# A change to a kernel

A Trainium2 kernel in raw Bass. Each change is traced through the code before it is run; then its result is given, and at the end why.

## The inputs

From the reference program:

~~~python
D_MODEL = 1024
BATCH = 1
SEQ = 256
DEPTH = 2
HEAD_DIM = 64
ATTN_WIDTH = D_MODEL // 2
ATTN_HEADS = ATTN_WIDTH // HEAD_DIM
KV_HEADS = 2
GROUP = ATTN_HEADS // KV_HEADS
IDX_HEADS = 16
IDX_DIM = 64
INDEX_TOPK = 256
Q_BLOCK = 128
CONV_WIDTH = D_MODEL // 4
CONV_KERNEL = 31
POOL_WIDTH = D_MODEL // 4
POOL_GROUPS = 4
POOL_GROUP_DIM = POOL_WIDTH // POOL_GROUPS
POOL_WINDOWS = (2, 4, 8, 16)
POOL_PAD = max(POOL_WINDOWS)
MIX_WIDTH = ATTN_WIDTH + CONV_WIDTH + POOL_WIDTH
D_FF = 4 * D_MODEL
PLE_DIM = 256
ROPE_THETA = 500000.0
ROPE_DIM = HEAD_DIM // 4
MAX_POS_OFFSET = 1024
NORM_EPS = 1e-6
LN_EPS = 1e-5
IN_SIZES = (
    ATTN_WIDTH,
    KV_HEADS * HEAD_DIM,
    KV_HEADS * HEAD_DIM,
    IDX_HEADS * IDX_DIM,
    IDX_DIM,
    IDX_HEADS,
    2 * CONV_WIDTH,
    POOL_WIDTH,
)
IN_WIDTH = int(sum(IN_SIZES))
IN_SPLITS = [int(v) for v in np.cumsum(IN_SIZES)[:-1]]
CHUNK = 64
EPS = 1e-6
LRU_WIDTH = D_MODEL
LRU_BLOCKS = 16
LRU_CONV = 4
LRU_C = 8.0
def setup_inputs(seed=0):
    out = dict(first_inputs(seed))
    for name, value in second_inputs(seed + 1).items():
        if name != "x":
            out[name + "_2"] = value
    return out
def setup_inputs(seed=0):
    import zlib
    import numpy as np
    out = dict(_drawn_inputs(seed))
    spreads = {}
    factors = {'conv_ln_b': 3.102,
     'ffn1_pre_g_2': 5.729,
     'ffn1_post_g_2': 8.0,
     'mix_pre_g_2': 2.745,
     'lru_conv_b_2': 5.661,
     'lru_b_a_2': 64.0,
     'lru_b_x_2': 64.0,
     'mix_post_g_2': 5.007,
     'ffn2_pre_g_2': 7.332,
     'ffn2_post_g_2': 26.484}
    for name, (base, spread) in spreads.items():
        noise = np.random.default_rng([zlib.crc32(name.encode()), seed]).standard_normal(out[name].shape)
        drawn = base * np.exp(spread * noise) if base else spread * noise
        out[name] = __import__('jax').numpy.asarray(drawn.astype(out[name].dtype))
    for name, factor in factors.items():
        out[name] = (out[name] * factor).astype(out[name].dtype)
    return out
~~~

## The kernel

This version passes the check below. Parts that the changes do not touch are left out, as marked.

~~~python
import math
from collections import Counter
import numpy as np
P = 128
S = 256
D = 1024
# ... lines 7 to 14 stand in the diff
FFN2_TILES = FFN2 // P
EPS = 1e-6
# ... lines 17 to 33 left out
OFF = -1.0e30
# ... lines 35 to 42 stand in the diff
        seq += [("down", j), ("up", j + 7)]
# ... lines 44 to 51 stand in the diff
    seq += [("xa", 0), ("v", 4), ("v", 5), ("xa", 1), ("v", 6), ("v", 7), ("xa", 2), ("xa", 3)]
    for j in range(4):
        seq += [("q", j), ("k", j)]
# ... lines 55 to 58 left out
    for gate, prod in (("ga", "lru"), ("gc", "sco")):
        for f in range(2):
            seq += [(gate, 2 * f), (gate, 2 * f + 1), (prod, 2 * f), (prod, 2 * f + 1)]
# ... lines 62 to 68 stand in the diff
class Count:
    def __init__(self, sem):
        self.sem, self.n = sem, 0
class Line:
    def __init__(self, eng, own):
        self.eng, self.own, self.latest = eng, own, None
    def do(self, ins, count=None, by=1):
        count = count or self.own
        ins.then_inc(count.sem, by)
        count.n += by
        self.latest = count
        return count.n
    def settle(self):
        if self.latest is not None:
            self.eng.wait_ge(self.latest.sem, self.latest.n)
class Bank:
    def __init__(self):
        self.free = None
    def take(self, pe, sem, value):
        if self.free is not None:
            pe.wait_ge(*self.free)
        self.free = (sem, value)
def build(nc, a, out):
# ... lines 92 to 94 left out
    f32, f32r, i32 = mybir.dt.float32, mybir.dt.float32r, mybir.dt.int32
# ... lines 96 to 102 stand in the diff
                at = place[0]
                place[0] += -(-int(np.prod(shape[1:])) * 4 // 32) * 32
                assert place[0] <= 229344, (name, place[0])
            assert at + int(np.prod(shape[1:])) * 4 <= 229344, name
            return nc.alloc_sbuf_tensor_at(name, shape, dtype, offset=at)
        UNIT = S * 4
        raw = sb("raw", 0, shape=[P, RAW, CHUNK])
        whi = sb("whi", 0, f32r, shape=[P, RING, CHUNK])
        wlo = sb("wlo", 0, f32r, shape=[P, RING, CHUNK])
        H = sb("H", 0, shape=[P, 2, D])
        xhl = sb("xhl", 0, f32r, shape=[P, KT, 2, S])
        xhi, xlo = xhl[:, :, 0, :], xhl[:, :, 1, :]
        R0 = place[0]
        bhl = sb("bhl", 0, f32r, shape=[P, 2, 32, S])
        bhi, blo = bhl[:, 0, :, :], bhl[:, 1, :, :]
        def unit(n):
            return R0 + n * UNIT
        FH = sb("FH", 0, at=unit(48), shape=[P, 4, 512])
# ... lines 121 to 140 left out
        ident = cst[:, 0:P]
# ... lines 142 to 180 left out
        junk1 = sb("junk1", 0, at=unit(20), shape=[P, 512])
        ang, turns, posf, ysin, ycos = (sb(n, 1, at=unit(56 + k)) for k, n in
# ... lines 183 to 189 stand in the diff
        Rg = sb("Rg", 8, at=unit(8))
        V = sb("V", 0, at=unit(16), shape=[P, 2, 2048])
# ... lines 192 to 198 left out
        XN2 = sb("XN2", 0, at=unit(22), shape=[P, D])
        junk2 = sb("junk2", 0, at=unit(26), shape=[P, 512])
# ... lines 201 to 214 stand in the diff
        def wide(t, u=0, n=8):
# ... lines 216 to 220 left out
        def quad(t):
            return t.rearrange("p (a n) -> p a n", n=P)
        def fcol(fb):
            return slice(fb * 512, (fb + 1) * 512)
        def cols(t):
            return slice(t * P, (t + 1) * P)
        def s1(L, name, j=0):
            return L * B1["end"] + B1[name] + j
        def s2(L, name, j=0):
            return LAYERS * B1["end"] + L * B2["end"] + AT2[name, j]
        def acc_bank(t, fb):
# ... lines 232 to 234 left out
            def nxt(name, by=1):
                seen[name] += by
                eng.wait_ge(sem[name], seen[name])
            nxt.seen = seen
            return nxt
        with nc.Block() as block:
            @block.sync
# ... lines 242 to 253 stand in the diff
                    for n in range(first, end):
                        k = PIECES * L + n
                        if n >= TAP_RING:
                            sp.wait_ge(sem["tap_used"], k - TAP_RING + 1)
                        sp.dma_start(tapw[n % TAP_RING][:, :, :].rearrange("p a n -> p (a n)"),
                                     a["taps"][k * P:(k + 1) * P, :]).then_inc(sem[f"tap_in{n % TAP_RING}"], 16)
                def load_par1(L):
                    sp.dma_start(par1[:, :], a["par1"][L * P:(L + 1) * P, :]).then_inc(sem["par_in"], 16)
                    sp.dma_start(PT[:, :, :].rearrange("p a n -> p (a n)"),
                                 a["p"][L * P:(L + 1) * P, :]).then_inc(sem["p_in"], 16)
                sp.dma_start(H[:, 0, :], a["x"][0:P, :]).then_inc(sem["x_in0"], 16)
                load_gain(1, 0)
                sp.dma_start(cst[:, 0:P], a["consts"][:, 0:P]).then_inc(sem["cst_in"], 16)
                load(0)
                sp.wait_ge(sem["g_in1"], 16)
                sp.dma_start(H[:, 1, :], a["x"][P:2 * P, :]).then_inc(sem["x_in1"], 16)
                sp.wait_ge(sem["w_in0"], 16)
                load(1)
                sp.dma_start(cst[:, K["freqs"]:], a["consts"][:, K["freqs"]:]).then_inc(sem["pos_in"], 16)
                sp.dma_start(pos1[:, :], a["pos1"]).then_inc(sem["pos_in"], 16)
                load(2)
                sp.dma_start(cst[:, P:K["freqs"]], a["consts"][:, P:K["freqs"]]).then_inc(sem["cst2_in"], 16)
                for L in range(LAYERS):
                    for s in range(s1(L, "inp"), s1(L, "end")):
# ... lines 278 to 281 left out
                        if s == 7:
                            load_gain(0, 1)
                            sp.dma_start(posi[:, :], a["pos2"]).then_inc(sem["posi_in"], 16)
                        if s == s1(L, "inp", 9):
                            sp.wait_ge(sem["xn_ready"], 8 * L + 4)
# ... lines 287 to 292 left out
                                sp.wait_ge(sem["split_free"], s1(L - 1, "ple") + 1)
# ... lines 294 to 300 left out
                            sp.wait_ge(sem["xn_ready"], 8 * L + 8)
# ... lines 302 to 314 left out
                            sp.wait_ge(sem["split_free"], s1(LAYERS - 1, "ple") + 1)
                            sp.dma_start(par2[:, 0:P2["end"]], a["par2"][L * P:(L + 1) * P, :]).then_inc(sem["par_in"], 16)
                            sp.wait_ge(sem["xn_ready"], 20 + 12 * L)
# ... lines 318 to 321 left out
                            sp.wait_ge(sem["xn_ready"], 24 + 12 * L)
# ... lines 323 to 330 left out
                                sp.wait_ge(sem["xn_ready"], 28 + 12 * L)
# ... lines 332 to 337 left out
                        sp.dma_start(out[:, t, fcol(fb)], H[:, t, fcol(fb)]).then_inc(sem["out_done"], 16)
                sp.wait_ge(sem["out_done"], 64)
            @block.gpsimd
            def _(pool):
# ... lines 342 to 362 left out
                for L in range(LAYERS):
                    if L:
                        pool.wait_ge(sem["split_free"], s1(L - 1, "ple") + 1)
# ... lines 366 to 369 left out
                    if L == 0:
                        pool.wait_ge(sem["cst2_in"], 16)
# ... lines 372 to 394 left out
                        post(t)
# ... lines 396 to 404 stand in the diff
                    for hd in range(RET_HEADS):
                        nxt("oq", 2)
# ... lines 407 to 417 left out
            def _(act):
                line = Line(act, Count(sem["act_own"]))
# ... lines 420 to 426 stand in the diff
                        n = at[0]
                        s, k = divmod(n, 2)
# ... lines 429 to 436 stand in the diff
                def sq_y(t, bank, last, junk, scale=1.0 / 32):
# ... lines 438 to 473 left out
                act.wait_ge(sem["x_in0"], 16)
# ... lines 475 to 478 left out
                act.wait_ge(sem["x_in1"], 16)
# ... lines 480 to 595 left out
                            act.wait_ge(sem["par_in"], 16 * (L + 1))
# ... lines 597 to 629 left out
                            act.wait_ge(sem["fa"], 2 * L + b + 1)
# ... lines 631 to 683 left out
                for L in range(LAYERS):
                    def ffn(name):
                        s0, m = s2(L, name + "first"), FFN_AT[L, name]
                        for n, (kind, j) in enumerate(ffn2_order()):
                            s = s0 + n
                            if kind == "first":
                                if j == 0:
                                    act.wait_ge(sem["fa"], 2 * m + 1)
                                    do(act.activation(tS[:, 0, :], ub[:, 0, :], ACT.Silu), counts["fg"])
                                    prep(s0 + 4)
                                elif j == 1:
                                    used(s0 + 1)
                                    do(act.activation(tS[:, 1, :], ub[:, 1, :], ACT.Silu), counts["fg"])
                                    prep(s0 + 5)
                                elif j == 3:
                                    first_hi(((0, 0),))
                            elif kind == "up":
                                used(s)
                                do(act.activation(units(tS[:, j % 2, :]), ub[:, 2 * (j % 2):2 * (j % 2) + 2, 0:S],
                                                  ACT.Copy), counts["a_out"])
                                prep(s + 3)
                                nxt("us")
                                do(act.activation(tS[:, j % 2, 0:S], tX[:, j % 2, 0:S], ACT.Silu), counts["act_out"])
                                nxt("hx")
# ... lines 708 to 720 stand in the diff
                                prep(end + 2)
                            sq_y(t, acc_bank, end, junk2, scale)
# ... lines 723 to 770 left out
                    act.wait_ge(sem["par_in"], 16 * (LAYERS + L + 1))
# ... lines 772 to 855 left out
            def _(dve):
                line = Line(dve, Count(sem["dve_own"]))
                do, settle, nxt = line.do, line.settle, waiter(dve)
# ... lines 859 to 865 stand in the diff
                    while at[0] <= 2 * min(upto, TOTAL - 1) + half_:
# ... lines 867 to 875 stand in the diff
                    gains_seen[slot] += 1
                    dve.wait_ge(sem[f"g_in{slot}"], 16 * gains_seen[slot])
# ... lines 878 to 928 left out
                    do(dve.tensor_scalar(yc, pf, -1.0, math.pi / 2, ALU.mult, ALU.add), counts["sin_in"])
# ... lines 930 to 939 left out
                    dve.wait_ge(sem["posi_in"], 16)
# ... lines 941 to 944 left out
                dve.wait_ge(sem["x_in0"], 16)
# ... lines 946 to 949 left out
                dve.wait_ge(sem["x_in1"], 16)
# ... lines 951 to 953 left out
                dve.wait_ge(sem["pos_in"], 32)
                angles_by_token()
                lo(3)
                for L in range(LAYERS):
                    s0 = s1(L, "inp")
                    dve.wait_ge(sem["cst2_in"], 16)
# ... lines 960 to 972 left out
                            dve.wait_ge(sem["sin_ready"], 1)
# ... lines 974 to 987 left out
                    def gated(t):
# ... lines 989 to 993 left out
                    def split(hi_, lo_, src, count):
                        settle()
                        do(dve.tensor_copy(hi_, src))
                        settle()
                        do(dve.tensor_tensor(lo_, src, hi_.bitcast(f32), ALU.subtract), counts[count])
# ... lines 999 to 1019 left out
                    dve.wait_ge(sem["pads_ready"], L + 1)
# ... lines 1021 to 1076 left out
                    dve.wait_ge(sem["par_in"], 16 * (L + 1))
# ... lines 1078 to 1088 left out
                    do(dve.tensor_scalar(cvar[:, :], acc[:, 3, 0:2], LN_EPS, None, ALU.add), counts["var_ready"])
# ... lines 1090 to 1117 left out
                        do(dve.tensor_tensor(x, x, x, ALU.mult), counts["fp"])
# ... lines 1119 to 1147 left out
                                dve.wait_ge(sem["p_in"], 16 * (L + 1))
# ... lines 1149 to 1183 left out
                dve.wait_ge(sem["sin_ready"], 2)
                do(dve.tensor_copy(trig2[:, 2, :], trig2[:, 0, :]))
                for L in range(LAYERS):
                    def softplus():
# ... lines 1188 to 1202 left out
                        do(dve.scalar_tensor_tensor(s_, s_, 1.0, t_, ALU.add, ALU.mult))
                        settle()
# ... lines 1205 to 1210 stand in the diff
                            nxt("fg")
                            if t:
                                used(s0 + 3)
                            else:
                                dve.wait_ge(sem["fa"], 2 * m + 2)
                            do(dve.tensor_tensor(FH[:, t, :], tS[:, t, :], ub[:, 2 + t, :], ALU.mult), counts["fp"])
                        for n, (kind, j) in enumerate(ffn2_order()):
# ... lines 1218 to 1225 left out
                            elif kind == "up":
# ... lines 1227 to 1233 left out
                                nxt("hh")
                                do(dve.tensor_tensor(blo[:, j, :], x, bhi[:, j, :].bitcast(f32), ALU.subtract),
# ... lines 1236 to 1243 stand in the diff
                                    do(dve.tensor_scalar(small[:, 0, :], lam, -1.0, 0.0, ALU.mult, ALU.max))
                                    do(dve.scalar_tensor_tensor(small[:, 1, :], lam, -1.0, lam, ALU.mult, ALU.max),
# ... lines 1246 to 1252 stand in the diff
                                lo(end + 2)
                            post(t, acc_bank)
# ... lines 1255 to 1261 left out
                    def sums(j, slot, dst, count):
# ... lines 1263 to 1266 left out
                    def decayed(hd):
                        nxt("sc2")
                        dve.wait_ge(sem["decay_in"], 16 * (L + 1))
# ... lines 1270 to 1304 left out
                    dve.wait_ge(sem["par_in"], 16 * (LAYERS + L + 1))
                    lo(sv + 5)
                    for n, (kind, j) in enumerate(mix_order()):
# ... lines 1308 to 1314 left out
                        lo(s + 3)
# ... lines 1316 to 1322 stand in the diff
                                for f in (2 * j, 2 * j + 1):
# ... lines 1324 to 1332 left out
                        elif kind in ("q", "k"):
                            dst, slot = (q2, 0) if kind == "q" else (k2, 1)
# ... lines 1335 to 1343 left out
                            if (kind, j) == ("k", 1):
                                dve.wait_ge(sem["sigs"], 8 * (L + 1))
                                settle()
                                do(dve.tensor_tensor(wide(Ig), wide(Ig), wide(Cg), ALU.mult))
                            elif (kind, j) == ("k", 2):
                                dve.wait_ge(sem["exd"], 3 * (L + 1))
# ... lines 1350 to 1420 left out
            def _(pe):
                nxt = waiter(pe)
                due = Counter()
                A_, U_ = [Bank() for _ in range(4)], [Bank() for _ in range(4)]
# ... lines 1425 to 1432 left out
                def arrive(s, k):
                    if arrived[0] < 2 * s + k + 1:
                        arrived[0] = 2 * s + k + 1
                        pe.wait_ge(sem["w_lo"], arrived[0])
                def give(last, event="split_free"):
                    last.then_inc(sem[event], 1)
# ... lines 1439 to 1441 left out
                def wide_tile(o, x_h, x_l, s, c0, first, last, width=512):
                    w_h, w_l = (w[:, s % RING, c0:c0 + width] for w in (whi, wlo))
                    pe.matmul(o, x_h, w_h, start=first, stop=False, skip_group_check=True)
                    pe.matmul(o, x_h, w_l, start=False, stop=False, skip_group_check=True)
                    return pe.matmul(o, x_l, w_h, start=False, stop=last, skip_group_check=True)
# ... lines 1447 to 1466 left out
                def columns(s0, n, fresh, unit_of, banks, t, ready=None, ends=0, free=True):
                    for c in range(n):
                        s = s0 + c
                        order = [(k, fb) for k in range(2) for fb in range(2)]
                        if c == n - 1 and ends:
                            order = [(k, fb) for fb in range(2) for k in range(2)]
# ... lines 1473 to 1484 left out
                def turn(t, bank, source, event):
                    for fb in range(2):
                        nxt(event)
                        fill(A_[bank(t, fb)], "x_ready")
                        for q in range(4):
                            last = pe.transpose(acc[:, bank(t, fb), q * P:(q + 1) * P],
                                                source[:, fb * 512 + q * P:fb * 512 + (q + 1) * P], ident)
                        give(last, "tr_done")
                def tail(s0, unit_of, bank, turned, ready=None, fresh=True, first=None, early=2):
                    def sums(t, fb):
# ... lines 1495 to 1510 left out
                def halves(s0, bank_of, take, turned, done):
                    for t in range(2):
                        for i in range(4):
# ... lines 1514 to 1522 left out
                                give(last)
# ... lines 1524 to 1530 stand in the diff
                        if gated and b == 0:
                            fill(U_[t], "fg")
                        else:
                            fill(U_[2 * b + t], "fp")
                    def turn_first(b, t):
                        pe.wait_ge(sem["fp"], fp0 + (t if gated else 2 * t + b) + 1)
                        A_[2 * b + t].take(pe, sem["hid"], hid0 + (2 * t + 1 if gated else 3 * t + b + 1))
                        for q in range(4):
                            last = pe.transpose(acc[:, 2 * b + t, q * P:(q + 1) * P],
                                                FH[:, 2 * b + t, q * P:(q + 1) * P], ident)
                        give(last, "tr_done")
                    halves(s0, lambda b, t: ub[:, 2 * b + t, :], take, turned0, "fa")
                    for n, (kind, j) in enumerate(order[:tail_at]):
                        s = s0 + n
                        if kind == "first":
                            if j == 3:
                                for b in range(1 if gated else 2):
                                    turn_first(b, 0)
                        elif kind == "up":
                            pair(s, j % 2, event)
# ... lines 1551 to 1556 stand in the diff
                                arrive(s, k)
                                u = 2 * j + k
                                for t in range(2):
                                    for fb in range(2):
                                        if (j, k) == (0, 0):
                                            fill(A_[acc_bank(t, fb)], "y_free")
                                        last = wide_tile(acc[:, acc_bank(t, fb), :], bhi[:, u, cols(t)], blo[:, u, cols(t)],
                                                         s, k * D + fb * 512, (j, k) == (0, 0), False)
                            give(last)
                    j0 = order[tail_at][1]
                    tail(s0 + tail_at, lambda i: 2 * j0 + i, acc_bank, turned1,
                         ready=lambda i: pe.wait_ge(sem["hid"], hid0 + hid_of(j0 + i // 2, event)), fresh=False)
# ... lines 1569 to 1575 stand in the diff
                        u = u0 + k0 + k
                        ins = wide_tile(bank, xh[:, u, cols(t)], xl[:, u, cols(t)], s, k * 512,
                                        first and k == 0, last and k == 3, width)
                    return ins
                pe.wait_ge(sem["cst_in"], 16)
                turn(0, acc_bank, XN1, "xn_ready")
                hid0 = 0
                for L in range(LAYERS):
# ... lines 1584 to 1634 left out
                    def pool_in(f):
# ... lines 1636 to 1733 left out
                                pe.wait_ge(sem["yc_ready"], 2 * L + g // 2 + 1)
# ... lines 1735 to 1760 left out
                    pe.wait_ge(sem["par_in"], 16 * (L + 1))
# ... lines 1762 to 1793 left out
                    def made(i):
# ... lines 1795 to 1804 left out
                    for t in range(2):
                        due["pd"] += 1
                        for fb in range(2):
                            U_[2 * t + fb].take(pe, sem["pd"], due["pd"])
# ... lines 1809 to 1827 left out
                                give(last, "half_done")
# ... lines 1829 to 1837 stand in the diff
                        due["sigs"] += 2
                        for place_ in A_[0:2]:
                            place_.take(pe, sem["sigs"], due["sigs"])
# ... lines 1841 to 1896 left out
                    for n, (kind, j) in enumerate(mix_order()):
# ... lines 1898 to 1906 left out
                        elif kind in ("q", "k"):
                            slot = 0 if kind == "q" else 1
# ... lines 1909 to 1942 left out
                        elif kind == "lru":
                            pe.wait_ge(sem["hid"], hid_y)
                            block_of(s, j, 1, "md", bhi, blo, 16)
                        elif kind == "sco":
                            pe.wait_ge(sem["hid"], hid_s)
# ... lines 1948 to 1954 left out
                            pe.wait_ge(sem["mx"], 4 * L + 4)
# ... lines 1956 to 1964 stand in the diff
    t = np.arange(P)
# ... lines 1966 to 1975 left out
        f, lo = n // 2, 64 * (n % 2)
# ... lines 1977 to 1998 left out
def block_chunks(m):
    k, n = m.shape
    return m.reshape(k // 512, 4, P, n // 512, 512).transpose(3, 0, 2, 1, 4).reshape(-1, P, CHUNK)
def twice(v):
    v = v.reshape(GROUPS, 64, -1).transpose(1, 0, 2).reshape(64, -1)
    return np.concatenate([v, v], axis=0)
# ... lines 2005 to 2015 left out
def both_gates(w_a, w_x):
    out = np.zeros((P, 8, 2, 64), np.float32)
    for f in range(8):
        out[0:64, f, 0], out[0:64, f, 1] = w_a[2 * f], w_x[2 * f]
# ... lines 2020 to 2026 stand in the diff
    for l in range(LAYERS):
        wl = v["w_in"][l]
# ... lines 2029 to 2046 left out
    for l in range(LAYERS):
        parts = {}
        for n in ("1", "2"):
            wl = v[f"ffn{n}_w_in_2"][l]
# ... lines 2051 to 2056 stand in the diff
        ga, gb, gc = np.split(gates, 3, axis=1)
        thirds = np.stack([z.reshape(D, 4, 256) for z in (sc, sh, sb)], axis=2).reshape(D, 3072)
# ... lines 2059 to 2088 left out
def kernel(**inputs):
    import concourse.bacc as bacc
# ... lines 2091 to 2097 stand in the diff
    build(nc, drams, out)
    r = run_bass_kernel_spmd(nc, [{f"in_{n}": z for n, z in arrays.items()}], core_ids=[0])
    return unpack(np.asarray(r.results[0]["out_h"]))
~~~

## The check

Each version is built for the chip and then run in the instruction-level simulator with its race detector on. The run must end, and the outputs must be finite and agree with the reference within bounds. A version can fail by a data race, a semaphore race, a deadlock, NaN or inf, wrong values, a read of memory that it has not written, or a refusal by the build. The simulator fills memory that was never written with NaN and refuses most reads of bytes that still belong to an earlier tile.

## Change 1, to the kernel above

~~~diff
--- before.py
+++ after.py
@@ -7,8 +7,9 @@
 KT = D // P
 LAYERS = 2
 RING = 4
-RAW = 2
+RAW = 4
 CHUNK = 2048
+SCRATCH = 1024
 HALF = CHUNK // 2
 FFN1 = 4096
 FFN2 = 2816
@@ -35,8 +36,16 @@
 UP1, DOWN1 = FFN1 // 256, FFN1 // 256
 N1 = dict(inp=11, out=4, ffn=UP1 + DOWN1, ple=1, gate=4)
 B1 = dict(inp=0, out=11, ffn=15, ple=47, gate=48, end=52)
-B2 = dict(f1=0, v=33, end=142, f2=109)
 OUT_ORDER = (0, 1, 6, 7, 2, 3, 4, 5)
+PRODUCTS = ("b11", "t1", "t3", "t2", "b22", "b21", "t4")
+QUARTERS = ("b11", "b12", "b22", "b21")
+QUARTER_AT = dict(b11=0, b21=1, b12=2, b22=3)
+LIES_IN = dict(b11="b11", t1="b11", t3="b12", t2="b11", b22="b22", b21="b21", t4="b11")
+DONE_WITH = dict(b11="t4", b12="t3", b22="b22", b21="b21")
+SUMS_AFTER = dict(b11=(("t1", "b12", "b11"), ("t3", "b22", "b12")), t1=(("t2", "b22", "b11"),), t2=(("t4", "b21", "b11"),))
+SUM_ORDER = ("t1", "t3", "t2", "t4")
+X_SUMS = dict(t1=0, t2=1, t3=2, b22=3)
+X_SUM_ORDER = (0, 1, 3, 2)
 def ffn1_order():
     seq = [("first", j) for j in range(4)] + [("up", 4), ("up", 5), ("up", 6)]
     for j in range(9):
@@ -44,8 +53,9 @@
     return seq + [("down", j) for j in range(9, 16)]
 def ffn2_order():
     seq = [("first", j) for j in range(4)] + [("up", j) for j in range(4, 10)]
+    seq += [("st", n) for n in range(len(PRODUCTS))] + [("up", 14), ("up", 15)]
     for j in range(6):
-        seq += [("down", j), ("up", 10 + 2 * j), ("up", 11 + 2 * j)]
+        seq += [("down", j), ("up", 16 + j)]
     return seq + [("down", j) for j in range(6, 11)]
 def mix_order():
     seq = [("v", j) for j in range(4)]
@@ -62,7 +72,46 @@
     return seq + [("mix", j) for j in range(4)]
 ORDER2 = [("f1" + n, j) for n, j in ffn2_order()] + mix_order() + [("f2" + n, j) for n, j in ffn2_order()]
 AT2 = {key: n for n, key in enumerate(ORDER2)}
+B2 = dict(end=len(ORDER2))
 FFN_AT = {(0, "f1"): 2, (0, "f2"): 3, (1, "f1"): 4, (1, "f2"): 5}
+FFN2_OPS = len(ffn2_order())
+def places():
+    free, came = [-1] * RAW, [0] * RAW
+    lies, loads, chunk, made = [], [], 0, 0
+    quarter = {}
+    def load(until):
+        nonlocal chunk
+        slot = min(range(RAW), key=lambda n: free[n])
+        loads.append((chunk, slot, free[slot]))
+        chunk += 1
+        came[slot] += 1
+        free[slot] = until
+        return slot, came[slot]
+    for s, key in enumerate([("", 0)] * (LAYERS * B1["end"]) + ORDER2 * LAYERS):
+        if not key[0].endswith("st"):
+            lies.append((*load(s), None))
+            continue
+        n, name = key[1], PRODUCTS[key[1]]
+        if n < len(QUARTERS):
+            q = QUARTERS[n]
+            quarter[q] = load(s - n + PRODUCTS.index(DONE_WITH[q]))
+        else:
+            loads.append(None)
+        slot, count = quarter[LIES_IN[name]]
+        if name[0] == "b":
+            lies.append((slot, count, None))
+        else:
+            lies.append((slot, 0, made + SUM_ORDER.index(name)))
+        if n == len(PRODUCTS) - 1:
+            made += len(SUM_ORDER)
+    return lies, loads
+LIES, LOADS = places()
+def quarters_of(s0):
+    got = {q: LOADS[s0 + n][1] for n, q in enumerate(QUARTERS)}
+    nth = {q: sum(1 for x in LOADS[:s0 + n + 1] if x and x[1] == got[q]) for n, q in enumerate(QUARTERS)}
+    return got, nth
+UNITS_AT = [s for s, key in enumerate([("", 0)] * (LAYERS * B1["end"]) + ORDER2 * LAYERS)
+            if key[0].endswith("st") and key[1] == 0]
 P1 = dict(conv_b=0, ln_g=4, ln_b=8, pool_scale=12, conv_pw=14, pool_w=1038, end=1294)
 P2 = dict(conv_w=0, conv_b=32, b_a=40, b_x=48, lam=56, sc_w=64, w_ax=88, end=1112, place=1624)
 K = dict(ident=0, tri=128, rcount=256, freqs=768, freq=776, end=778)
@@ -96,7 +145,7 @@
     ACT, ALU, AX = mybir.ActivationFunctionType, mybir.AluOpType, mybir.AxisListType
     TOTAL = LAYERS * (B1["end"] + B2["end"])
     with ExitStack() as ctx:
-        place = [16640]
+        place = [SCRATCH + 256]
         def sb(name, units, dtype=f32, at=None, shape=None):
             shape = shape or [P, units, S]
             if at is None:
@@ -183,7 +232,11 @@
                                         enumerate(("ang", "turns", "posf", "ysin", "ycos")))
         place[0] = free_at
         par2 = sb("par2", 0, shape=[P, P2["place"]])
+        XA_AT = place[0]
         XA = sb("XA", 0, shape=[P, 8, 3 + S])
+        UB = sb("UB", 0, at=XA_AT, shape=[P, 4, 512])
+        sxh = sb("sxh", 0, f32r, at=unit(24), shape=[P, 16, P])
+        sxl = sb("sxl", 0, f32r, at=unit(56), shape=[P, 16, P])
         DEC = sb("DEC", 0, at=free_at + P2["w_ax"] * 4, shape=[P, RET_HEADS * RSPAN])
         SM = cst[:, K["rcount"]:K["rcount"] + RSPAN]
         Ag = sb("Ag", 8, at=unit(0))
@@ -201,14 +254,14 @@
         acc = ctx.enter_context(nc.psum_tensor("acc", [P, 4, 512], f32))
         ub = ctx.enter_context(nc.psum_tensor("ub", [P, 4, 512], f32))
         rb = acc[:, 3, S:S + PAIRS]
-        names = ("x_in0 x_in1 cst_in cst2_in pos_in posi_in par_in p_in decay_in g_in0 g_in1 w_in0 w_in1 w_in2 w_in3 out_done w_hi w_lo split_free "
+        names = ("x_in0 x_in1 cst_in cst2_in pos_in posi_in par_in p_in decay_in g_in0 g_in1 w_in0 w_in1 w_in2 w_in3 w_in4 w_in5 w_in6 w_in7 out_done w_hi w_lo split_free "
                  "act_own dve_own pool_own ssy ssh ry rh y_free h_ready xn_ready tr_done xh x_ready half_done pd us "
                  "a_out hx hh hid sg_ready act_out in_free qk_ready cd_ready xz za zr zt ze scaled ah dots_done relu_ready relu_used "
                  "scores_done masked_out sm_ready exp_ready pt_done pt_ready pv_done tap_in0 tap_in1 tap_in2 tap_in3 tap_used "
                  "spare_ready cz yt_done yc_ready c_ready mean_done ha_ready sq_ready stat_done var_ready rstd_ready spread_ready rb_ready sig_ready "
                  "pool_in pool_out pads_ready aux_ready prod_ready sin_in sin_ready p_ready gates_done root_in "
                  "root_ready coef_ready has xs sd md sigs exd va oq ro sm2 pv2 rp rph rx sc2 mh mx mixed par_free "
-                 "va_done fa fg fp fr").split()
+                 "va_done fa fg fp fr summed s_sum s_hi s_ready st_act st_dve st_g st_fh").split()
         sem = {n: ctx.enter_context(nc.semaphore(n)) for n in names}
         def two(t, u):
             return t[:, u:u + 2, :].rearrange("p a n -> p (a n)")
@@ -242,12 +295,15 @@
             def _(sp):
                 done = Counter()
                 def load(s, parts=(0, 1)):
+                    if LOADS[s] is None:
+                        return
+                    chunk, slot, until = LOADS[s]
                     for k in parts:
-                        n, c = 2 * s + k, slice(k * HALF, (k + 1) * HALF)
-                        if s >= RAW:
-                            sp.wait_ge(sem["w_lo"], n - 2 * RAW + 1)
-                        sp.dma_start(raw[:, s % RAW, c], a["w"][s * P:(s + 1) * P, c]).then_inc(
-                            sem[f"w_in{n % (2 * RAW)}"], 16)
+                        c = slice(k * HALF, (k + 1) * HALF)
+                        if until >= 0:
+                            sp.wait_ge(sem["w_lo"], 2 * until + k + 1)
+                        sp.dma_start(raw[:, slot, c], a["w"][chunk * P:(chunk + 1) * P, c]).then_inc(
+                            sem[f"w_in{2 * slot + k}"], 16)
                 def load_gain(slot, row):
                     sp.dma_start(gain[:, slot, :], a["gains"][row * P:(row + 1) * P, :]).then_inc(sem[f"g_in{slot}"], 16)
                 def load_taps(L, first, end):
@@ -396,9 +452,8 @@
                     for t in range(2):
                         pre(t)
                 for L in range(LAYERS):
-                    if L == 0:
-                        pool.wait_ge(sem["split_free"], s1(LAYERS - 1, "ple") + 1)
-                        do(pool.memset(XA[:, :, 0:3], 0.0), counts["pads_ready"])
+                    pool.wait_ge(sem["st_fh"], 4 * L + 2)
+                    do(pool.memset(XA[:, :, 0:3], 0.0), counts["pads_ready"])
                     for t in range(2):
                         post(t, 4 * EPS)
                         pre(t)
@@ -420,7 +475,7 @@
                 do, settle, nxt = line.do, line.settle, waiter(act)
                 counts = {n: Count(sem[n]) for n in (
                     "fr fg w_hi ssy ssh xh a_out hh sg_ready act_out relu_ready exp_ready pt_ready c_ready za ze ah "
-                    "yc_ready pool_in sq_ready sig_ready sin_ready root_ready oq rph mh va sigs exd").split()}
+                    "yc_ready pool_in sq_ready sig_ready sin_ready root_ready oq rph mh va sigs exd s_hi st_act st_g").split()}
                 at = [0]
                 def prep(upto, half_=1):
                     while at[0] <= 2 * min(upto, TOTAL - 1) + half_:
@@ -429,8 +484,12 @@
                         if s >= RING and k == 0:
                             act.wait_ge(sem["split_free"], s - RING + 1)
                         c = slice(k * HALF, (k + 1) * HALF)
-                        act.wait_ge(sem[f"w_in{n % (2 * RAW)}"], 16 * (n // (2 * RAW) + 1))
-                        do(act.activation(whi[:, s % RING, c], raw[:, s % RAW, c], ACT.Copy), counts["w_hi"])
+                        slot, came, made = LIES[s]
+                        if made is None:
+                            act.wait_ge(sem[f"w_in{2 * slot + k}"], 16 * came)
+                        else:
+                            act.wait_ge(sem["summed"], 2 * made + k + 1)
+                        do(act.activation(whi[:, s % RING, c], raw[:, slot, c], ACT.Copy), counts["w_hi"])
                         at[0] += 1
                 def used(s):
                     act.wait_ge(sem["split_free"], s + 1)
@@ -708,13 +767,34 @@
                                 do(act.activation(bhi[:, j, :], tX[:, j % 2, 0:S], ACT.Copy), counts["hh"])
                                 if j == 4:
                                     first_hi(((0, 1),))
+                                elif 5 <= j <= 8:
+                                    i = X_SUM_ORDER[j - 5]
+                                    nxt("s_sum")
+                                    do(act.activation(sxh[:, 4 * i:4 * i + 4, :], quad(UB[:, i, :]), ACT.Copy), counts["s_hi"])
+                                elif j == 14:
+                                    for t in range(2):
+                                        nxt("tr_done")
+                                        do(act.activation(bhi[:, 10:14, cols(t)], quad(acc[:, t, :]), ACT.Copy), counts["hh"])
+                            elif kind == "st":
+                                prep(s + 3)
+                                if j == 0:
+                                    used(s)
+                                    act.wait_ge(sem["s_ready"], 4 * (m - 2) + 4)
+                                    do(act.activation(UB[:, 0, :], acc[:, 0, :], ACT.Copy), counts["st_act"])
+                                elif j == 3:
+                                    used(s)
+                                    do(act.activation(UB[:, 1, :], acc[:, 0, :], ACT.Copy), counts["st_act"])
+                                elif j >= 5:
+                                    act.wait_ge(sem["st_dve"], 5 * (m - 2) + j - 3)
+                                    x = UB[:, 8 - j, :]
+                                    do(act.activation(x, x, ACT.Silu), counts["st_g"])
                             else:
-                                prep(min(s + 3, s0 + 32))
+                                prep(min(s + 3, s0 + FFN2_OPS - 1))
                                 if (name, j) == ("f1", 4):
                                     nxt("root_in")
                                     do(act.activation(small[:, 2, :], small[:, 1, :], ACT.Exp, scale=-1.0),
                                        counts["root_ready"])
-                        return s0 + 32
+                        return s0 + FFN2_OPS - 1
                     def norms(end, scale, more=True):
                         for t in range(2):
                             if t:
@@ -859,7 +939,7 @@
                 counts = {n: Count(sem[n]) for n in (
                     "fp w_lo y_free h_ready xn_ready x_ready hx hid us pd xs sd md rp rx mx mixed sm2 root_in coef_ready "
                     "par_free p_ready in_free zr masked_out scaled qk_ready relu_used sm_ready prod_ready ha_ready "
-                    "var_ready spread_ready sin_in c_ready has").split()}
+                    "var_ready spread_ready sin_in c_ready has summed s_sum s_ready st_dve st_fh").split()}
                 at = [0]
                 gains_seen = [0, 0]
                 def lo(upto, half_=1):
@@ -867,9 +947,21 @@
                         s, k = divmod(at[0], 2)
                         c = slice(k * HALF, (k + 1) * HALF)
                         dve.wait_ge(sem["w_hi"], at[0] + 1)
-                        do(dve.tensor_tensor(wlo[:, s % RING, c], raw[:, s % RAW, c], whi[:, s % RING, c].bitcast(f32),
+                        do(dve.tensor_tensor(wlo[:, s % RING, c], raw[:, LIES[s][0], c], whi[:, s % RING, c].bitcast(f32),
                                              ALU.subtract), counts["w_lo"])
                         at[0] += 1
+                        s0 = max((u for u in UNITS_AT if u <= s), default=-len(PRODUCTS))
+                        if k and s - s0 < len(PRODUCTS):
+                            weight_sums(s0, PRODUCTS[s - s0])
+                def weight_sums(s0, behind):
+                    slot, nth = quarters_of(s0)
+                    for _, plus, minus in SUMS_AFTER.get(behind, ()):
+                        settle()
+                        for k in range(2):
+                            c = slice(k * HALF, (k + 1) * HALF)
+                            dve.wait_ge(sem[f"w_in{2 * slot[plus] + k}"], 16 * nth[plus])
+                            do(dve.tensor_tensor(raw[:, slot[minus], c], raw[:, slot[plus], c], raw[:, slot[minus], c],
+                                                 ALU.subtract), counts["summed"])
                 def used(s):
                     dve.wait_ge(sem["split_free"], s + 1)
                 def gain_in(slot):
@@ -1205,6 +1297,26 @@
                         do(dve.scalar_tensor_tensor(s_, s_, 2.0, relu_, ALU.mult, ALU.add))
                         settle()
                         do(dve.tensor_scalar(coef, s_, -8.0, None, ALU.mult), counts["coef_ready"])
+                    def input_sum(n):
+                        h, l = xhi.bitcast(f32), xlo.bitcast(f32)
+                        (h11, h12, h21, h22), (l11, l12, l21, l22) = (
+                            [x[:, k:k + 4, cols(t)] for t in range(2) for k in (0, 4)] for x in (h, l))
+                        sums, e, g = [quad(UB[:, i, :]) for i in range(4)], quad(FH[:, 2, :]), quad(FH[:, 3, :])
+                        settle()
+                        if n in (0, 3):
+                            p, q, op = ((h21, l21), (h22, l22), ALU.add) if n == 0 else ((h11, l11), (h21, l21), ALU.subtract)
+                            do(dve.tensor_tensor(e, p[0], q[0], op))
+                            do(dve.tensor_tensor(g, p[1], q[1], op))
+                            settle()
+                            do(dve.tensor_tensor(sums[0 if n == 0 else 2], e, g, ALU.add), counts["s_sum"])
+                        elif n == 1:
+                            do(dve.tensor_tensor(sums[1], sums[0], h11, ALU.subtract))
+                            settle()
+                            do(dve.tensor_tensor(sums[1], sums[1], l11, ALU.subtract), counts["s_sum"])
+                        else:
+                            do(dve.tensor_tensor(sums[3], h12, sums[1], ALU.subtract))
+                            settle()
+                            do(dve.tensor_tensor(sums[3], sums[3], l12, ALU.add), counts["s_sum"])
                     def ffn(name):
                         s0, m = s2(L, name + "first"), FFN_AT[L, name]
                         def first(t):
@@ -1236,8 +1348,43 @@
                                    counts["hid"])
                                 if j == 4:
                                     first_lo(((0, 1),))
+                                if 4 <= j <= 7:
+                                    input_sum(j - 4)
+                                if 6 <= j <= 9:
+                                    i = X_SUM_ORDER[j - 6]
+                                    nxt("s_hi")
+                                    do(dve.tensor_tensor(sxl[:, 4 * i:4 * i + 4, :], quad(UB[:, i, :]),
+                                                         sxh[:, 4 * i:4 * i + 4, :].bitcast(f32), ALU.subtract), counts["s_ready"])
+                                elif j == 14:
+                                    for t in range(2):
+                                        nxt("hh")
+                                        do(dve.tensor_tensor(blo[:, 10:14, cols(t)], quad(acc[:, t, :]),
+                                                             bhi[:, 10:14, cols(t)].bitcast(f32), ALU.subtract), counts["hid"])
+                            elif kind == "st":
+                                u = m - 2
+                                if j == 4:
+                                    dve.wait_ge(sem["st_act"], 2 * u + 2)
+                                    do(dve.tensor_tensor(UB[:, 2, :], UB[:, 1, :], acc[:, 1, :], ALU.add), counts["st_dve"])
+                                    settle()
+                                    do(dve.tensor_tensor(UB[:, 3, :], UB[:, 2, :], acc[:, 2, :], ALU.add), counts["st_dve"])
+                                elif j == 5:
+                                    used(s - 1)
+                                    settle()
+                                    do(dve.tensor_tensor(UB[:, 2, :], UB[:, 2, :], acc[:, 3, :], ALU.add), counts["st_dve"])
+                                elif j == 6:
+                                    used(s - 1)
+                                    do(dve.tensor_tensor(FH[:, 0, :], UB[:, 0, :], acc[:, 0, :], ALU.add), counts["st_dve"])
+                                lo(s + 3)
+                                if j == 6:
+                                    dve.wait_ge(sem["st_g"], 2 * u + 2)
+                                    settle()
+                                    do(dve.tensor_tensor(FH[:, 0, :], FH[:, 0, :], UB[:, 2, :], ALU.mult), counts["st_fh"])
+                                    used(s)
+                                    do(dve.tensor_tensor(FH[:, 1, :], UB[:, 1, :], acc[:, 2, :], ALU.add), counts["st_dve"])
+                                    settle()
+                                    do(dve.tensor_tensor(FH[:, 1, :], FH[:, 1, :], UB[:, 3, :], ALU.mult), counts["st_fh"])
                             else:
-                                lo(min(s + 3, s0 + 32))
+                                lo(min(s + 3, s0 + FFN2_OPS - 1))
                                 if (name, j) == ("f1", 3):
                                     dve.wait_ge(sem["par_in"], 16 * (LAYERS + L + 1))
                                     lam = par2[:, P2["lam"]:P2["lam"] + 8]
@@ -1246,7 +1393,7 @@
                                        counts["root_in"])
                                 elif (name, j) == ("f1", 5):
                                     softplus()
-                        return s0 + 32
+                        return s0 + FFN2_OPS - 1
                     def norms(end, more=True):
                         for t in range(2):
                             if t:
@@ -1316,7 +1463,7 @@
                         if kind == "xa":
                             slot = (0, 0, 0, 1)[j]
                             if j == 0:
-                                dve.wait_ge(sem["pads_ready"], LAYERS + 1)
+                                dve.wait_ge(sem["pads_ready"], LAYERS + 1 + L)
                             sums(j, slot, XA[:, 2 * j:2 * j + 2, 3:], "xs")
                             for k in range(4):
                                 settle()
@@ -1524,7 +1671,31 @@
                             elif part:
                                 give(last, done)
                     xs_seen[0] += 4
-                def ffn(s0, order, event, tail_at, hid0, turned0, turned1):
+                def product(u, s, name):
+                    if name == "t1":
+                        pe.wait_ge(sem["s_ready"], 4 * u + 4)
+                    n = dict(b11=0, t1=1, t3=2, t2=0, b22=3, b21=0, t4=2)[name]
+                    event, value = dict(b11=("st_act", 2 * u + 1), t1=("st_dve", 5 * u + 1), t3=("st_dve", 5 * u + 2),
+                                        t2=("st_act", 2 * u + 2), b22=("st_dve", 5 * u + 3), b21=("st_dve", 5 * u + 4),
+                                        t4=("st_dve", 5 * u + 5))[name]
+                    A_[n].take(pe, sem[event], value)
+                    for k in range(4):
+                        arrive(s, k // 2)
+                        if name in X_SUMS:
+                            x_h, x_l = (x[:, 4 * X_SUMS[name] + k, :] for x in (sxh, sxl))
+                        else:
+                            half_, t = dict(b11=(0, 0), b21=(4, 0), t4=(4, 1))[name]
+                            x_h, x_l = (x[:, half_ + k, cols(t)] for x in (xhi, xlo))
+                        last = wide_tile(acc[:, n, :], x_h, x_l, s, k * 512, name not in ("t2", "t4") and k == 0, k == 3)
+                    give(last)
+                def turn_unit(u, hid):
+                    for t in range(2):
+                        pe.wait_ge(sem["st_fh"], 2 * u + t + 1)
+                        A_[t].take(pe, sem["hid"], hid + t)
+                        for q in range(4):
+                            last = pe.transpose(acc[:, t, q * P:(q + 1) * P], FH[:, t, q * P:(q + 1) * P], ident)
+                        give(last, "tr_done")
+                def ffn(s0, order, event, tail_at, hid0, turned0, turned1, unit_no=None):
                     gated = event == "us"
                     fp0 = due["fp"]
                     def take(b, t):
@@ -1551,6 +1722,10 @@
                             if j == 4:
                                 for b in range(1 if gated else 2):
                                     turn_first(b, 1)
+                            elif gated and j == 14:
+                                turn_unit(unit_no, hid0 + 10)
+                        elif kind == "st":
+                            product(unit_no, s, PRODUCTS[j])
                         else:
                             pe.wait_ge(sem["hid"], hid0 + hid_of(j, event))
                             for k in range(2):
@@ -1569,7 +1744,7 @@
                 def hid_of(j, event):
                     if event == "pd":
                         return max(j + 1, 5)
-                    return max(2 * j, 3)
+                    return max(3, *(u - 1 if u < 10 else 11 if u < 14 else 9 if u == 14 else u - 3 for u in (2 * j, 2 * j + 1)))
                 def wide_block(s, k0, t, bank, first, last, xh, xl, u0=0, width=512):
                     for k in range(4):
                         arrive(s, k // 2)
@@ -1829,9 +2004,9 @@
                     xs_seen[0] += 4
                 for L in range(LAYERS):
                     XN_in = XN1 if L == 0 else XN2
-                    ffn(s2(L, "f1first"), ffn2_order(), "us", 29, hid0, lambda: turn(1, acc_bank, XN_in, "xn_ready"),
-                        lambda: turn(0, acc_bank, XN2, "xn_ready"))
-                    hid0 += 20
+                    ffn(s2(L, "f1first"), ffn2_order(), "us", FFN2_OPS - 4, hid0, lambda: turn(1, acc_bank, XN_in, "xn_ready"),
+                        lambda: turn(0, acc_bank, XN2, "xn_ready"), 2 * L)
+                    hid0 += 18
                     sv = s2(L, "v", 0)
                     def lru_gates(p):
                         pe.wait_ge(sem["has"], 4 * L + p + 1)
@@ -1956,9 +2131,9 @@
                     tail(s2(L, "mix", 0), lambda i: 8 + i, acc_bank, lambda: turn(0, acc_bank, XN2, "xn_ready"),
                          ready=mixed, first=lambda: turn_m(1), early=1)
                     last_one = L + 1 == LAYERS
-                    ffn(s2(L, "f2first"), ffn2_order(), "us", 29, hid0, lambda: turn(1, acc_bank, XN2, "xn_ready"),
-                        (lambda: None) if last_one else (lambda: turn(0, acc_bank, XN2, "xn_ready")))
-                    hid0 += 20
+                    ffn(s2(L, "f2first"), ffn2_order(), "us", FFN2_OPS - 4, hid0, lambda: turn(1, acc_bank, XN2, "xn_ready"),
+                        (lambda: None) if last_one else (lambda: turn(0, acc_bank, XN2, "xn_ready")), 2 * L + 1)
+                    hid0 += 18
 def constants():
     c = np.zeros((P, K["end"]), np.float32)
     c[:, 0:P] = np.eye(P)
@@ -2020,7 +2195,8 @@
         out[64:P, f, 0], out[64:P, f, 1] = w_x[2 * f + 1], w_a[2 * f + 1]
     return out.reshape(P, 8 * P)
 def in_order(parts, order):
-    return [parts[name][j][None] for name, j in order]
+    return [parts[name][QUARTER_AT[QUARTERS[j]] if name.endswith("st") else j][None] for name, j in order
+            if not name.endswith("st") or j < len(QUARTERS)]
 def lay_out(v):
     w, par1, par2, ps, gains, taps = [], [], [], [], [], []
     heads = [half * 4 + f for f in range(4) for half in range(2)]
@@ -2051,6 +2227,7 @@
             both = np.stack([wl[:, 0:FFN2].reshape(D, FFN2_TILES, P), wl[:, FFN2:].reshape(D, FFN2_TILES, P)], axis=2)
             parts[f"f{n}up"] = chunks(tiles(both.reshape(D, 2 * FFN2)))
             parts[f"f{n}first"] = block_chunks(np.concatenate([wl[:, 0:512], wl[:, FFN2:FFN2 + 512]], axis=1))
+            parts[f"f{n}st"] = block_chunks(np.concatenate([wl[:, FFN2 + 1280:FFN2 + 1792], wl[:, 1280:1792]], axis=1))
             parts[f"f{n}down"] = column_chunks(v[f"ffn{n}_w_out_2"][l])
         m = v["w_mix_in_2"][l]
         xa, ya, q, k, vv, g, sb, sc, sh, gates = np.split(m, [1024, 2048, 3072, 4096, 6144, 8192, 9216, 10240, 11264], axis=1)
@@ -2091,7 +2268,7 @@
     from concourse import mybir
     from concourse.bass_utils import run_bass_kernel_spmd
     arrays = lay_out({k: np.asarray(v) for k, v in inputs.items()})
-    nc = bacc.Bacc("TRN2", target_bir_lowering=False, num_devices=1)
+    nc = bacc.Bacc("TRN2", target_bir_lowering=False, num_devices=1, dynamic_dma_scratch_size=SCRATCH)
     drams = {n: nc.dram_tensor(f"in_{n}", z.shape, mybir.dt.from_np(z.dtype), kind="ExternalInput").ap()
              for n, z in arrays.items()}
     out = nc.dram_tensor("out_h", (P, 2, D), mybir.dt.float32, kind="ExternalOutput").ap()
~~~

### Trace

1. The diff in order.
- `RAW` goes from 2 to 4, and `SCRATCH` is 1024.
- `B2` shrinks, and new tables appear: `PRODUCTS`, `QUARTERS`, `LIES_IN`, `DONE_WITH`, `SUMS_AFTER`.
- `ffn2_order` gains seven ("st", n) entries after ("up", 9).
- `places()`, `LIES`, `LOADS`, `quarters_of` and `UNITS_AT` map each step to a raw slot, a load and a wait.
- In SBUF, `place` starts at 1280; `UB` lies over `XA`; `sxh` and `sxl` are at units 24 and 56.
- Semaphores w_in4 to w_in7 and summed, s_sum, s_hi, s_ready, st_* are added.
- SP's `load` goes by `LOADS`, and Pool clears the `XA` pads in each layer.
- ACT's `prep` goes by `LIES`, with "st" work on `UB` and `sxh`.
- DVE's `lo` calls `weight_sums`, and `input_sum` and "st" work are added.
- PE gets `product`, `turn_unit` and a new `hid_of`.
- On the host, `in_order` and `lay_out` reorder the chunks, and Bacc gets the smaller scratch.

2. Space. `raw` grows by 2 x 2048 x 4 = 16384 bytes and the start drops by 16640 - 1280 = 15360, a net 1024 bytes. The total needs left-out declarations, so it cannot be formed. `UB` is 8192 bytes inside `XA`'s 8 x 259 x 4 = 8288.

3. Intended unit, by hand. For s0 = first "st" step, the four slots hold s0-4 to s0-1; b11, b12, b22, b21 take them in turn. Sums: behind b11, t1 = b12 - b11 into b11's slot and t3 = b22 - b12 into b12's; behind t1, t2 = b22 - t1; behind t2, t4 = b21 - t2. The execution order t1, t3, t2, t4 equals `SUM_ORDER`. b12's slot is released after t3's split, b22's after step 4, b21's after step 5, b11's after step 6. Every sum has read its source by then. On their own these lifetimes hold, and `load` closes the overwrite with `sp.wait_ge(sem["w_lo"], 2 * until + k + 1)`.

4. Which keys count as "st"? `places()` tests `if not key[0].endswith("st")`. The keys come from `ORDER2 = [("f1" + n, j) for n, j in ffn2_order()]`, so they include ("f1first", 0) to ("f1first", 3). The string "f1first" ends in r, s, t, so `endswith("st")` is true for it. The four "first" steps of every feed-forward block are therefore handled as products 0 to 3. `UNITS_AT` has the same test, so ("f1first", 0) and ("f2first", 0) start a unit as well. `in_order` uses `name.endswith("st")` and reorders those chunks too.

5. What happens to "first" at s0 = 104 (2 x 52)? `in_order` gives chunks 0, 2, 3, 1. LIES: first0 is b11 with its own slot; first1 is "t1", lying in b11's slot with made 0; first2 is "t3" in b12's slot; first3 is "t2" in b11's slot. DVE's `lo(104)` finds `s - s0` = 0 and runs `weight_sums`, so t1 and t3 overwrite raw slots. `lo(105)` makes t2 and `lo(107)` makes t4. Hence first1 to first3 split sums of weights where plain weights are meant. PE's "first" path still runs `halves(s0, ...)`. The hidden blocks 0 to 3 come out finite but wrong, on any schedule that finishes.

6. Does that first pass hang? t1's wait is summed >= 1, t3's is 3, t2's is 5; sums t1 and t3 follow `lo(104)`, t2 follows `lo(105)`. Loads 105 to 107 wait only for the splits of earlier steps 101 to 103, and up 4 (s = 108) takes b12's slot after w_lo of 106. No cycle appears in the printed lines; SP's other waits between loads are left out.

7. Counting `summed`. The "first" pass adds four sums x 2 halves = 8 increments. But `made += len(SUM_ORDER)` runs only at `n == len(PRODUCTS) - 1`, n = 6, which "first" (n up to 3) never reaches. So the true "st" unit (s = 114 to 120) still has made = 0: t1 waits for 1, t3 for 3, t2 for 5, t4 for 7 and 8. `summed` already stands at 8. Every one of these waits passes at once.

8. Does something else order ACT's read behind DVE's sum? For t1, ACT's `prep(s + 3)` at up 8 follows its `nxt("hx")` at up 7; whether DVE's `lo` for that step precedes hx is left out, so t1 may be ordered by accident. t4 decides. ACT prepares s = 120 at "st" j = 3, where `prep(s + 3)` comes before `used(s)`. Its waits are `split_free >= 117` (product 116, t3, finished) and `summed >= 7`, both free of t4's sum.

9. On DVE, t4's sum follows `lo(117)`, from `lo(s + 3)` at "st" j = 0. It needs `settle()` and w_in of b21, then writes `raw[:, slot["b11"], c]`. Product 116 needs w_lo only of step 116, via `arrive(s, k // 2)`. ACT's earlier waits, s_ready at j = 0 and used(114), come from before that sum. PE's bank takes up to t3 wait on older values. No chain reaches the sum, so the ACT read and the DVE write of b11's slot are unordered.

10. Later blocks are worse. At f2 in layer 0, made is 4, so "f2first" 1 waits for summed >= 9, while two passes have already given 16. The deficit grows by 8 at each block.

11. Remaining places, briefly. w_in counts use the same slot counts in `LIES` and `quarters_of`, and a slot is refilled only after w_lo of its last use. For `hid_of`: up 4 to 9 give six counts beside three earlier, up 14 is the tenth with value 9, `turn_unit` uses hid0 + 10 and + 11, and the total of 18 agrees with `hid0 += 18`. The new DVE sums each have at most one PSUM input (`acc`). Pool touches only SBUF. The Trainium skill's Vector engine page says that a wait is needed for a same-engine read after write, and `settle()` supplies it in `input_sum`.

12. Weighing. The suffix test catches "first" as well as "st". It leads to certain wrong hidden values in blocks 0 to 3 and, earlier in the judging, to a `summed` count that no longer protects raw. The race detector watches during the run, while values are compared only after the end. The unordered ACT read and DVE write of b11's raw slot should therefore be met first, with wrong values behind it.

Verdict before the run: it fails with a data race (chance of passing: 3 in 100).

### Result

The version failed with a data race.

~~~text
RaceCondition: Single-core race (core 0)
READ(raw_49) without proper synchronization with prior op WRITE(raw_49) which is DVE instruction #744, but this READ is only synchronized with DVE instructions through #741.
Prior Instruction I-7222 : DVE TensorTensor wait:S[w_in0]>=464 out=[dt.float32@raw_49_set+4096:[[8192, 128], [1, 1024]]] in=[dt.float32@raw_49_set:[[8192, 128], [1, 1024]], dt.float32@raw_49_set+4096:[[8192, 128], [1, 1024]]] op=AluOpType.subtract  update:S[summed]++1
Current Instruction I-3291 : ACT Activation wait:S[summed]>=7 out=[dt.float32r@whi_50_set:[[8192, 128], [1, 1024]]] in=[dt.float32@raw_49_set+4096:[[8192, 128], [1, 1024]], 0, 1, 0] func=ActivationFunctionType.Copy  update:S[w_hi]++1
~~~

## Trying a fix

Steps 4, 7, 8 and 9 found it: ACT's wait `summed`>=7 is t4's count with made = 3, already met by sums made for "first". DVE #744 writes the slot after that; #741 precedes it. Exact matching must replace the suffix test in `places`, `UNITS_AT` and `in_order`.

~~~diff
--- before.py
+++ after.py
@@ -89,5 +89,5 @@
         return slot, came[slot]
     for s, key in enumerate([("", 0)] * (LAYERS * B1["end"]) + ORDER2 * LAYERS):
-        if not key[0].endswith("st"):
+        if key[0][2:] != "st":
             lies.append((*load(s), None))
             continue
@@ -112,5 +112,5 @@
     return got, nth
 UNITS_AT = [s for s, key in enumerate([("", 0)] * (LAYERS * B1["end"]) + ORDER2 * LAYERS)
-            if key[0].endswith("st") and key[1] == 0]
+            if key[0][2:] == "st" and key[1] == 0]
 P1 = dict(conv_b=0, ln_g=4, ln_b=8, pool_scale=12, conv_pw=14, pool_w=1038, end=1294)
 P2 = dict(conv_w=0, conv_b=32, b_a=40, b_x=48, lam=56, sc_w=64, w_ax=88, end=1112, place=1624)
@@ -2196,6 +2196,6 @@
     return out.reshape(P, 8 * P)
 def in_order(parts, order):
-    return [parts[name][QUARTER_AT[QUARTERS[j]] if name.endswith("st") else j][None] for name, j in order
-            if not name.endswith("st") or j < len(QUARTERS)]
+    return [parts[name][QUARTER_AT[QUARTERS[j]] if name[2:] == "st" else j][None] for name, j in order
+            if name[2:] != "st" or j < len(QUARTERS)]
 def lay_out(v):
     w, par1, par2, ps, gains, taps = [], [], [], [], [], []
~~~

Only "f1st" and "f2st" now match; "first", "f1first" and "f2first" keep plain chunks. Each unit then makes four sums, eight increments, and `made` grows by four, so the waits are exact. The risk is what the early stop hid: SP's left-out waits before the b22 and b21 loads, storage shared by `UB`, `XA`, `sxh` and `XN2`, and the sums' signs. The printed orders and signs agree when recounted, so a pass is likelier than not. Chance of passing: 75 in 100.

The patched version passed the check.

The run confirms that exact matching removes the fault and that no second one shows in the simulator; the patched version was not run on a chip. The patch cures the fault and gives up no overlap and no part of the change. The run does not test the three hunks apart, so none is proven alone: the one in `in_order` restores the plain order of the "first" chunks, which only a comparison of values would show.

## Why change 1 failed

A wait for a count protects a read only if it cannot be met before the write that it stands for. An increment that the wait did not count is safe when it is ordered after the wait, or after the increments that the wait counted. Here the suffix test made the "first" steps issue eight increments that `made` never tallied. They came before the sums of the real unit, so they met the wait before t4's sum was written. Before the change each raw slot was written by loads alone, which `w_in` and `w_lo` guarded. The Trainium skill's architecture overview calls unsynchronised access to the same memory a real hazard. A chip could split a half-made sum, and the "first" weights are wrong in any case.

The trace in hindsight. Step 4 found the suffix match, step 7 the stale count, and steps 8 and 9 followed t4 to the unordered pair, which the message confirms.

Two claims are false. Step 4 is too broad where it says "every feed-forward block": in `places` the steps below `LAYERS * B1["end"]` carry the key ("", 0), so only the "f1first" and "f2first" steps are handled as products. Step 11: "six counts beside three earlier, up 14 is the tenth with value 9". `hid_of` gives up 9 the value 8, so two counts lie beside the six, and up 14 is the ninth, as its value 9 says. The verdict rested on neither.

Step 8 left t1's order open because of left-out lines; the result names t4. The wrong values of step 5 were never compared, since the race stopped the version first; the patched version lacks that fault, as "first" no longer matches.

To carry over. When a change selects steps by a name's suffix, test the suffix against every existing key. Where a semaphore's expected value is tallied in a table, recount the increments actually issued against the point where the tally advances.
